# A change to a kernel

A Trainium2 kernel in Tile. Each change is traced through the code before it is run; then its result is given, and at the end why.

## The inputs

From the reference program:

~~~python
D_MODEL = 1024
BATCH = 1
SEQ = 1024
DEPTH = 1
CHUNK = 64
Q_BLOCK = 128
PLE_DIM = 256
EPS = 1e-6
ROPE_THETA = 500000.0
RET_HEADS = 8
RET_DK = 64
RET_DV = 64
RET_THETA = 10000.0
RET_W = RET_HEADS * RET_DV
DSA_HEADS = 8
DSA_HEAD_DIM = 64
DSA_ROPE = DSA_HEAD_DIM // 4
DSA_NOPE = DSA_HEAD_DIM - DSA_ROPE
DSA_LATENT = 128
DSA_VDIM = 64
DSA_W = DSA_HEADS * DSA_VDIM
TOPK_MAX = 256
IDX_HEADS = 8
IDX_DIM = 32
IDX_ROPE = IDX_DIM // 4
MIX_W = RET_W + DSA_W
IN_SPLITS = (RET_HEADS * RET_DK, RET_HEADS * RET_DK, RET_W, RET_W,
             DSA_HEADS * DSA_HEAD_DIM, DSA_LATENT, DSA_ROPE, DSA_W,
             IDX_HEADS * IDX_DIM, IDX_DIM, IDX_HEADS)
IN_WIDTH = sum(IN_SPLITS)
kernel_name = "hybrid_retention_dsa_block"
_first_inputs = setup_inputs
_narrow_inputs = setup_inputs
_drawn_inputs = setup_inputs
def setup_inputs(seed: int = 0) -> dict:
    key = jax.random.key(seed)
    ks = jax.random.split(key, 13)
    f32 = jnp.float32
    def normal(k, shape, scale):
        return jax.random.normal(k, shape, f32) * scale
    def gain(k, shape):
        return 1.0 + 0.01 * jax.random.normal(k, shape, f32)
    return {
        "x": normal(ks[0], (BATCH, SEQ, D_MODEL), 1.0),
        "p": normal(ks[1], (DEPTH, BATCH, SEQ, PLE_DIM), 1.0),
        "positions": jnp.arange(SEQ, dtype=jnp.int32),
        "norm_mix": gain(ks[2], (DEPTH, D_MODEL)),
        "w_in": normal(ks[3], (DEPTH, D_MODEL, IN_WIDTH), D_MODEL ** -0.5),
        "ret_norm": gain(ks[4], (DEPTH, RET_W)),
        "kv_norm": gain(ks[5], (DEPTH, DSA_LATENT)),
        "w_uk": normal(ks[6], (DEPTH, DSA_HEADS, DSA_NOPE, DSA_LATENT), DSA_NOPE ** -0.5),
        "w_uv": normal(ks[7], (DEPTH, DSA_HEADS, DSA_LATENT, DSA_VDIM), DSA_LATENT ** -0.5),
        "w_out": normal(ks[8], (DEPTH, MIX_W, D_MODEL), MIX_W ** -0.5),
        "norm_ple": gain(ks[9], (DEPTH, D_MODEL)),
        "w_ple_gate": normal(ks[10], (DEPTH, D_MODEL, D_MODEL), D_MODEL ** -0.5),
        "w_ple_proj": normal(ks[11], (DEPTH, PLE_DIM, D_MODEL), PLE_DIM ** -0.5),
        "norm_final": gain(ks[12], (D_MODEL,)),
    }
def setup_inputs(seed=0):
    import zlib
    import numpy as np
    out = dict(_first_inputs(seed))
    spreads = {}
    factors = {}
    for name, (base, spread) in spreads.items():
        noise = np.random.default_rng([zlib.crc32(name.encode()), seed]).standard_normal(out[name].shape)
        drawn = base * np.exp(spread * noise) if base else spread * noise
        out[name] = jnp.asarray(drawn.astype(out[name].dtype))
    for name, factor in factors.items():
        out[name] = (out[name] * factor).astype(out[name].dtype)
    return out
def setup_inputs(seed=0):
    out = dict(_narrow_inputs(seed))
    wider = {'norm_mix': 6.57, 'ret_norm': 12.0, 'kv_norm': 12.0, 'norm_ple': 12.0, 'norm_final': 6.5}
    for name, times in wider.items():
        mean = out[name].mean()
        out[name] = (mean + times * (out[name] - mean)).astype(out[name].dtype)
    return out
def setup_inputs(seed=0):
    import zlib
    import numpy as np
    out = dict(_drawn_inputs(seed))
    spreads = {}
    factors = {'kv_norm': 3.049, 'norm_ple': 2.753}
    for name, (base, spread) in spreads.items():
        noise = np.random.default_rng([zlib.crc32(name.encode()), seed]).standard_normal(out[name].shape)
        drawn = base * np.exp(spread * noise) if base else spread * noise
        out[name] = jnp.asarray(drawn.astype(out[name].dtype))
    for name, factor in factors.items():
        out[name] = (out[name] * factor).astype(out[name].dtype)
    return out
~~~

## The kernel

This version passes the check below. Parts that the changes do not touch are left out, as marked.

~~~python
import math
from contextlib import ExitStack
import numpy as np
import concourse.bass as bass
import concourse.tile as tile
from concourse import mybir
F32 = mybir.dt.float32
FR = mybir.dt.float32r
BF = mybir.dt.bfloat16
I32 = mybir.dt.int32
U16 = mybir.dt.uint16
I16 = mybir.dt.int16
AF = mybir.ActivationFunctionType
OP = mybir.AluOpType
AX = mybir.AxisListType
PSUM = bass.MemoryType.PSUM
DRAM = bass.MemoryType.DRAM
S = 1024
D = 1024
NT = 8
EPS = 1e-6
MAGIC = 12582912.0
def _cody():
    c1 = 6.28125
    r = 2.0 * math.pi - c1
    c2 = float((np.array([r], np.float32).view(np.uint32) & np.uint32(0xFFFF8000)).view(np.float32)[0])
    c3 = float(np.float32(r - c2))
    return c1, c2, c3
CODY = _cody()
PI_LO = float(np.nextafter(np.float32(math.pi), np.float32(0)))
O_RQ, O_RK, O_RV, O_RG, O_DQ, O_DC, O_DPE, O_DG, O_IQ, O_IK, O_IW = (
    0, 512, 1024, 1536, 2048, 2560, 2688, 2704, 3216, 3472, 3504)
GAM = [1.0 - 2.0 ** (-5 - h) for h in range(8)]
CI = 0
CV = CI + 128
CG = CV + 16
CM = CG + 2048
CE = CM + 1024
CF = CE + 128
CN = CF + 128
WK = 9
TI = [7, 6, 4, 2, 3, 5]
OFF = [64 * i * (i + 1) for i in range(NT + 1)]
NSC = OFF[NT]
# ... lines 45 to 75 left out
def columns():
# ... lines 77 to 88 left out
    for g in range(4):
        for half in range(2):
            blocks.append(np.concatenate([O_RQ + 64 * (2 * g + h) + 32 * half + np.arange(32) for h in range(2)]
                                         + [O_RK + 64 * (2 * g + h) + 32 * half + np.arange(32) for h in range(2)]))
    blocks += [O_DC + np.arange(128)] + q + [i1]
    return p1, np.stack(blocks)
def take(w, cols):
    wz = np.concatenate([w, np.zeros((w.shape[0], 1), w.dtype)], 1)
    return wz[:, np.where(cols < 0, w.shape[1], cols)]
# ... lines 98 to 109 left out
    o["pT"] = c(a["p"][0, 0].T)
    o["pos"] = c(a["positions"].reshape(1, S))
    o["w_p1"] = c(take(w, p1).reshape(8, 128, 384))
    o["w_t"] = c(take(w, blocks.ravel()).reshape(2, 4, 128, 13, 128).transpose(3, 0, 2, 1, 4))
    n = np.concatenate([np.arange(O_RV, O_RV + 512), np.arange(O_RG, O_RG + 512), np.arange(O_DG, O_DG + 512)])
    o["w_n"] = c(take(w, n).reshape(4, 2, 128, 6, 256).transpose(3, 0, 2, 1, 4))
    uk = a["w_uk"][0]
    ukz = np.zeros((8, 128, 128), uk.dtype)
    ukz[:, :, 16:64] = uk.transpose(0, 2, 1)
    ukz[:, :, 80:128] = uk.transpose(0, 2, 1)
    o["w_uk"] = c(ukz.transpose(1, 0, 2))
    o["w_uv"] = c(a["w_uv"][0].transpose(1, 0, 2).reshape(128, 512))
    o["w_out"] = c(a["w_out"][0].reshape(8, 128, 1024))
    o["w_gate"] = c(a["w_ple_gate"][0].reshape(8, 128, 1024))
    o["w_ple"] = c(a["w_ple_proj"][0].reshape(2, 128, 1024))
    o["vecs"] = c(np.concatenate([a["norm_mix"][0].reshape(8, 128).T, a["norm_ple"][0].reshape(8, 128).T,
                                  a["kv_norm"][0].reshape(1, 128).T], 1))
    o["ret_norm"] = c(a["ret_norm"].reshape(1, 512))
    o["norm_final"] = c(a["norm_final"].reshape(1, 1024))
    o["cst"] = consts()
    return o
def body(nc, tc, ap, dbg=None):
    with ExitStack() as ctx:
        _body(ctx, nc, tc, ap, dbg or {})
def _body(ctx, nc, tc, ap, dbg):
    V, A, G, T, Y = nc.vector, nc.scalar, nc.gpsimd, nc.tensor, nc.sync
    def f(t):
        return t.bitcast(F32)
    def pool(name, **kw):
        return tc.tile_pool(name=name, bufs=kw.pop("bufs", 1), reuse_waits="tile", **kw)
    def out_dbg(name, src):
        if name in dbg:
            Y.dma_start(dbg[name], src)
    def rows_to_all(src, n):
        return bass.AP(tensor=src.tensor, offset=src.offset, ap=[[0, 128], [1, n]])
    cpool = ctx.enter_context(pool("consts"))
    dram = ctx.enter_context(tc.tile_pool(name="dram", bufs=1, space=DRAM))
    tiny = ctx.enter_context(pool("tiny", bufs=2))
    mid = ctx.enter_context(ExitStack())
    mpool = mid.enter_context(pool("mid"))
    cst = cpool.tile([128, CG], F32, name="cst")
    vecs = cpool.tile([128, 17], F32, name="vecs")
    same = cpool.tile([128, 128], F32, name="same")
    rstd = cpool.tile([128, NT], F32, name="rstd")
    wi = mpool.tile([128, NT, 8], F32, name="wi")
    bias = mpool.tile([128, NSC], BF, name="bias")
    ones1 = cpool.tile([128, 1], F32, name="ones1")
    mhalf = cpool.tile([128, 16], F32, name="mhalf")
    ident = cst[:, CI:CI + 128]
    G.memset(mhalf, -0.5)
    V.memset(ones1, 1.0)
    d_kp = dram.tile([2, 16, S], F32, name="d_kp")
    d_ik = dram.tile([2, 32, S], F32, name="d_ik")
    d_iq = dram.tile([2, 32, 8, S], F32, name="d_iq")
    d_qs = dram.tile([2, 64, 8, S], F32, name="d_qs")
    d_f = [dram.tile([128, 2, S], F32, name=f"d_f{g}") for g in range(4)]
    d_v = [dram.tile([128, NT, 128], F32, name=f"d_v{g}") for g in range(4)]
    d_g = [dram.tile([128, NT, 128], F32, name=f"d_g{g}") for g in range(4)]
    d_dg = dram.tile([128, NT, 512], F32, name="d_dg")
    d_mix = dram.tile([NT, 128, 1024], F32, name="d_mix")
    d_xa = dram.tile([NT, 128, 1024], F32, name="d_xa")
    d_pp = dram.tile([NT, 128, 1024], F32, name="d_pp")
    d_xb = dram.tile([NT, 128, 1024], F32, name="d_xb")
    ps = ctx.enter_context(ExitStack())
    psA = ps.enter_context(pool("psA", space=PSUM))
    def big():
        return psA.tile([128, S], F32, name="big", bufs=2)
    def nb(tag="nb"):
        return psA.tile([128, 512], F32, name=tag, bufs=2)
# ... lines 179 to 181 left out
    xhi = [xpool.tile([128, S], FR, name=f"xhi{k}") for k in range(NT)]
    xlo = [xpool.tile([128, S], FR, name=f"xlo{k}") for k in range(NT)]
    def load_w(src, b):
        n = 512 // b * b
        raw = wpool.tile([128, 512], F32, name="wraw", bufs=4)[:, :n].rearrange("p (a b) -> p a b", b=b)
        Y.dma_start(raw, src)
        hi = wpool.tile([128, 512], FR, name="whi", bufs=6)[:, :n].rearrange("p (a b) -> p a b", b=b)
        lo = wpool.tile([128, 512], FR, name="wlo", bufs=6)[:, :n].rearrange("p (a b) -> p a b", b=b)
        A.activation(hi, raw, AF.Copy)
        G.tensor_tensor(out=lo, in0=raw, in1=f(hi), op=OP.subtract)
        return hi, lo
    rt = ctx.enter_context(ExitStack())
    rpool = rt.enter_context(pool("rot"))
    rstd_b = rpool.tile([128, S], F32, name="rstd_b")
    retn_b = rpool.tile([128, 512], F32, name="retn_b")
    wk_ = rt.enter_context(pool("work", bufs=WK))
    def wk(name, dt=F32):
        return wk_.tile([128, 1024], dt, name=name, tag="wk")
    def split(src, name, lo_engine=None):
        hi, lo = wk(name + "h", FR), wk(name + "l", FR)
        A.activation(hi, src, AF.Copy)
        (lo_engine or G).tensor_tensor(out=lo, in0=src, in1=f(hi), op=OP.subtract)
        return hi, lo
    p1 = ctx.enter_context(ExitStack())
    p1p = p1.enter_context(pool("p1"))
    acc = p1p.tile([128, S], F32, name="acc")
    def pair(name, dt=F32):
        return p1p.tile([128, 2, S], dt, name=name, tag="pair", bufs=3)
    raws = [pair("xraw") for k in range(NT // 2)]
    def load_x(k):
        raw = raws[k // 2][:, k % 2]
        g = vecs[:, k:k + 1]
        cuts = (slice(0, 512), slice(512, 1024)) if k == 0 else (slice(0, S),)
        for c in cuts:
            A.dma_start(raw[:, c], ap["xT"][128 * k:128 * k + 128, c])
        for c in cuts:
            A.activation(xhi[k][:, c], raw[:, c], AF.Copy, scale=g)
            V.scalar_tensor_tensor(xlo[k][:, c], raw[:, c], g, f(xhi[k])[:, c], op0=OP.mult, op1=OP.subtract)
    def add_squares(k):
        raw = raws[k // 2][:, k % 2]
        if k == 0:
            A.activation(acc, raw, AF.Square)
        else:
            A.activation(raw, raw, AF.Square)
            V.tensor_tensor(out=acc, in0=acc, in1=raw, op=OP.add)
    w1 = []
    zero = p1p.tile([128, 512], BF, name="zero")
# ... lines 229 to 231 left out
    for n in range(11):
        T.matmul(warm, zero[:, :128], zero, start=True, stop=True)
    posi = p1p.tile([128, S], I32, name="posi")
    for k in range(NT):
        w1.append(load_w(ap["w_p1"][k][:, None], 384))
        if k == 0:
            Y.dma_start(vecs, ap["vecs"])
        load_x(k)
        if k == 2:
            Y.dma_start(cst, ap["cst"][:, :CG])
            Y.dma_start(posi, rows_to_all(ap["pos"], S))
        if k > 0:
            add_squares(k - 1)
    add_squares(NT - 1)
    Y.dma_start(same, ap["cst"][:, CF:CN])
    Y.dma_start(retn_b, rows_to_all(ap["ret_norm"], 512))
    P1 = [big(), big()]
    PI = [[nb(), nb()]]
    for k in range(NT):
        hi, lo = w1[k]
        for blk in range(3):
            wh, wl = (t[:, 0, 128 * blk:128 * blk + 128] for t in (hi, lo))
            for h in range(2):
                sl = slice(512 * h, 512 * h + 512)
                o = P1[h][:, 512 * blk:512 * blk + 512] if blk < 2 else PI[0][h]
                T.matmul(o, wh, xhi[k][:, sl], start=k == 0, stop=False)
                T.matmul(o, wh, xlo[k][:, sl], start=False, stop=False)
                T.matmul(o, wl, xhi[k][:, sl], start=False, stop=k == 7)
    def t_block(b, outs):
        ws = [load_w(ap["w_t"][b, kg], 128) for kg in range(2)]
        for h in range(2):
            sl = slice(512 * h, 512 * h + 512)
            for k in range(NT):
                wh, wl = (t[:, k % 4] for t in ws[k // 4])
                T.matmul(outs[h], wh, xhi[k][:, sl], start=k == 0, stop=False)
                T.matmul(outs[h], wh, xlo[k][:, sl], start=False, stop=False)
                T.matmul(outs[h], wl, xhi[k][:, sl], start=False, stop=k == 7)
    def rsqrt(out, ssum, n, w):
        a = tiny.tile([128, 16], F32, name="rs_a")[:, :w]
        y = tiny.tile([128, 16], F32, name="rs_y")[:, :w]
        z = tiny.tile([128, 16], F32, name="rs_z")[:, :w]
        V.tensor_scalar(a, ssum, 1.0 / n, EPS, op0=OP.mult, op1=OP.add)
        G.tensor_tensor(out=y, in0=a, in1=mhalf[:, :w], op=OP.pow)
        V.tensor_tensor(out=z, in0=y, in1=y, op=OP.mult)
        V.tensor_tensor(out=z, in0=z, in1=a, op=OP.mult)
        V.tensor_scalar(z, z, -0.5, 1.5, op0=OP.mult, op1=OP.add)
        V.tensor_tensor(out=out, in0=y, in1=z, op=OP.mult)
    cosr = rpool.tile([128, S], F32, name="cosr")
    sinr = rpool.tile([128, S], F32, name="sinr")
    cosx = wk("cosx")
    sinx = wk("sinx")
    def angles(col, cos_t):
        V.tensor_scalar(cos_t, posi, cst[:, CV + col:CV + col + 1], None, op0=OP.mult)
    def tables(cos_t, sin_t):
        ang, kk = cos_t, sin_t
        V.tensor_scalar(kk, ang, 1.0 / (2.0 * math.pi), MAGIC, op0=OP.mult, op1=OP.add)
        V.tensor_scalar(kk, kk, -MAGIC, None, op0=OP.add)
        for c in CODY:
            V.scalar_tensor_tensor(ang, kk, -c, ang, op0=OP.mult, op1=OP.add)
        V.tensor_scalar(ang, ang, PI_LO, -PI_LO, op0=OP.min, op1=OP.max)
        A.activation(sin_t, ang, AF.Sin)
        A.activation(cos_t, ang, AF.Sin, scale=0.5)
        A.activation(cos_t, cos_t, AF.Square)
        V.tensor_scalar(cos_t, cos_t, -2.0, 1.0, op0=OP.mult, op1=OP.add)
    angles(1, cosx)
    tables(cosx, sinx)
    angles(0, cosr)
    def spread(dst, col):
        for h in range(2):
            pr = nb("ib")
            for j in range(4):
                T.matmul(pr[:, 128 * j:128 * j + 128], col[:, 4 * h + j:4 * h + j + 1].to_broadcast([128, 128]), ident,
                         start=True, stop=True)
            A.activation(dst[:, 512 * h:512 * h + 512], pr, AF.Copy)
    def evacuate(b):
        it = wk("it")
        for h in range(2):
            A.activation(it[:, 512 * h:512 * h + 512], PI[b][h], AF.Copy)
        return it
    pss = nb("ib")
    for j in range(NT):
        T.matmul(pss[:, j:j + 1], acc[:, 128 * j:128 * j + 128], ones1, start=True, stop=True)
    rsqrt(rstd, pss[:, :NT], D, NT)
    spread(rstd_b, rstd)
    for t in (cosx, sinx):
        V.tensor_tensor(out=t, in0=t, in1=rstd_b, op=OP.mult)
    it0 = evacuate(0)
    PI.append([nb("ib"), nb("ib")])
    t_block(12, PI[1])
    it1 = evacuate(1)
    def two(t):
        return t.rearrange("p (x t) -> p x t", x=2)
    def rotate(pab, cos_t, sin_t, h):
        sl = slice(512 * h, 512 * h + 512)
        ma, mb = wk("ma"), wk("mb")
        p2, a2, b2 = two(pab), two(ma), two(mb)
        V.tensor_tensor(out=a2, in0=p2, in1=cos_t[:, None, sl].to_broadcast([128, 2, 512]), op=OP.mult)
        V.scalar_tensor_tensor(b2[:, 0], p2[:, 1], -1.0, sin_t[:, sl], op0=OP.mult, op1=OP.mult)
        V.tensor_tensor(out=b2[:, 1], in0=p2[:, 0], in1=sin_t[:, sl], op=OP.mult)
        return ma, mb
    def put_plain(b, it):
        V.tensor_tensor(out=it, in0=it, in1=rstd_b, op=OP.mult)
        hi, lo = split(it, "i")
        j0, nj = (8, 16) if b == 0 else (24, 8)
        for n, t in enumerate((hi, lo)):
            Y.dma_start(d_iq[n, j0:j0 + nj].rearrange("j h t -> (j h) t"), f(t)[:8 * nj])
            if b == 1:
                Y.dma_start(d_ik[n, 8:32], f(t)[64:88])
    put_plain(0, it0)
    xo, xs = pair("xo"), [pair(f"xs{n}", FR) for n in range(2)]
    for h in range(2):
        sl = slice(512 * h, 512 * h + 512)
        ma, mb = rotate(P1[h], cosx, sinx, h)
        V.tensor_tensor(out=xo[:, :, sl], in0=two(ma), in1=two(mb), op=OP.add)
        A.activation(xs[0][:, :, sl], xo[:, :, sl], AF.Copy)
        (V if h else G).tensor_tensor(out=xs[1][:, :, sl], in0=xo[:, :, sl], in1=f(xs[0])[:, :, sl], op=OP.subtract)
        pw = big()
        for j in range(4):
# ... lines 350 to 362 left out
    p1.close()
    out_dbg("wi", wi)
    SL = {i: slice(OFF[i], OFF[i + 1]) for i in range(NT)}
    tk = ctx.enter_context(ExitStack())
    sc = tk.enter_context(pool("scores")).tile([128, NSC - OFF[2]], F32, name="sc")
    tkp = tk.enter_context(pool("topk"))
    ix = ctx.enter_context(ExitStack())
    ixp = ix.enter_context(pool("idx"))
    ks = ixp.tile([96, S], FR, name="ks")
    for n, lk in enumerate((0, 0, 1)):
        Y.dma_start(f(ks)[32 * n:32 * n + 32], d_ik[lk])
    for i in TI:
        w = 128 * (i + 1)
        qs = ixp.tile([96, 8, 128], FR, name="qs", bufs=2)
        tsl = slice(128 * i, 128 * i + 128)
        Y.dma_start(f(qs)[0:64], d_iq[:, :, :, tsl].rearrange("n r h t -> (n r) h t"))
        Y.dma_start(f(qs)[64:96], d_iq[0, :, :, tsl])
        so = OFF[i] - OFF[2]
        dst = sc[:, so:so + w]
        for h in range(8):
            rel = wk("rel")
            if h % 4 > 1 if w <= 512 else h % 3 > 1:
                pbs = [(c0, min(w, c0 + 512), nb("ib")) for c0 in range(0, w, 512)]
            else:
                pbs = [(0, w, big())]
            for b0, b1, pb in pbs:
                for c0 in range(b0, b1, 512):
                    c1 = min(b1, c0 + 512)
                    T.matmul(pb[:, c0 - b0:c1 - b0], qs[:, h], ks[:, c0:c1], start=True, stop=True)
                A.activation(rel[:, b0:b1], pb[:, :b1 - b0], AF.Relu, scale=32.0 ** -0.5)
            if h == 0:
                V.tensor_scalar(dst, rel[:, :w], wi[:, i, 0:1], 0.0, op0=OP.mult, op1=OP.add)
            else:
                V.scalar_tensor_tensor(dst, rel[:, :w], wi[:, i, h:h + 1], dst, op0=OP.mult, op1=OP.add)
        V.memset(sc[0:64, so + w - 64:so + w], -3.0e38)
    ix.close()
    out_dbg("sc", sc)
    def n_chunk(c, func, place=nb):
        ws = [load_w(ap["w_n"][c, kg], 256) for kg in range(4)]
        for tg in range(2):
            for a in range(4):
                j = 4 * tg + a
                if a % 2 == 0:
                    pb = place().rearrange("p (a b) -> p a b", b=256)
                    st = wpool.tile([128, 2, 256], F32, name="nst", bufs=3)
                tsl = slice(128 * j, 128 * j + 128)
                for k in range(NT):
                    wh, wl = (t[:, k % 2] for t in ws[k // 2])
                    T.matmul(pb[:, a % 2], xhi[k][:, tsl], wh, start=k == 0, stop=False)
                    T.matmul(pb[:, a % 2], xhi[k][:, tsl], wl, start=False, stop=False)
                    T.matmul(pb[:, a % 2], xlo[k][:, tsl], wh, start=False, stop=k == 7)
                A.activation(st[:, a % 2], pb[:, a % 2], func, scale=rstd[:, j:j + 1])
                if a % 2 == 0:
                    continue
                if c < 2:
                    s3 = st.rearrange("p a (h d) -> p (a h) d", d=64)
                    mean = tiny.tile([128, 8], F32, name="mean")
                    V.tensor_reduce(mean, s3, AX.X, OP.add)
                    V.tensor_scalar(mean, mean, 1.0 / 64.0, None, op0=OP.mult)
                    G.tensor_tensor(out=s3, in0=s3, in1=mean[:, :, None].to_broadcast([128, 8, 64]), op=OP.subtract)
                elif c < 4:
                    G.tensor_tensor(out=st, in0=st, in1=retn_b[:, None, 256 * (c - 2):256 * (c - 2) + 256]
                                    .to_broadcast([128, 2, 256]), op=OP.mult)
                if c < 4:
                    for a2 in range(2):
                        dst = d_v[2 * c + a2] if c < 2 else d_g[2 * (c - 2) + a2]
                        Y.dma_start(dst[:, j - 1:j + 1], st.rearrange("p a (g c) -> g p a c", g=2)[a2])
                else:
                    A.dma_start(d_dg[:, j - 1:j + 1, 256 * (c - 4):256 * (c - 4) + 256], st)
    for c, func in ((2, AF.Silu), (3, AF.Silu), (0, AF.Copy), (1, AF.Copy)):
        n_chunk(c, func)
    for g in range(4):
        gam = wk("gam")[:, :512]
        Y.dma_start(gam, ap["cst"][:, CG + 512 * g:CG + 512 * g + 512])
        cg, sg = wk("cg"), wk("sg")
        for t, src in ((cg, cosr), (sg, sinr)):
            G.tensor_tensor(out=two(t), in0=two(src), in1=gam[:, None].to_broadcast([128, 2, 512]), op=OP.mult)
        pb = [big(), big()]
        for x2 in range(2):
            t_block(2 * g + x2, [pb[h][:, 512 * x2:512 * x2 + 512] for h in range(2)])
        for h in range(2):
            ma, mb = rotate(pb[h], cg, sg, h)
            o = wk("o")
            G.tensor_tensor(out=o, in0=ma, in1=mb, op=OP.add)
            Y.dma_start(d_f[g][:, :, 512 * h:512 * h + 512], two(o))
    ck = ctx.enter_context(ExitStack())
    ckp = ck.enter_context(pool("latent"))
    ckh, ckl = ckp.tile([128, S], FR, name="ckh"), ckp.tile([128, S], FR, name="ckl")
    pc = [nb("ib"), nb("ib")]
    t_block(8, pc)
    cr, cq = wk("cr"), wk("cq")
    for h in range(2):
        sl = slice(512 * h, 512 * h + 512)
        V.tensor_tensor(out=cr[:, sl], in0=pc[h], in1=rstd_b[:, sl], op=OP.mult)
    A.activation(cq, cr, AF.Square)
    pk = nb("ib")
    for j in range(NT):
        T.matmul(pk[:, j:j + 1], cq[:, 128 * j:128 * j + 128], ones1, start=True, stop=True)
    rkv = cpool.tile([128, NT], F32, name="rkv")
    rsqrt(rkv, pk[:, :NT], 128, NT)
    def q_block(b):
        pq = big() if b == 1 else None
        pq = [pq[:, 512 * h:512 * h + 512] for h in range(2)] if b == 1 else [nb(), nb()]
        t_block(9 + b, pq)
        q = wk("q")
        for h in range(2):
            sl = slice(512 * h, 512 * h + 512)
            V.tensor_tensor(out=q[:, sl], in0=pq[h], in1=rstd_b[:, sl], op=OP.mult)
        hi, lo = split(q, "q")
        for n, t in enumerate((hi, lo)):
            Y.dma_start(d_qs[n, 16 + 16 * b:32 + 16 * b].rearrange("j h t -> (j h) t"), f(t))
    q_block(0)
    spread(cq, rkv)
    V.scalar_tensor_tensor(cr, cr, vecs[:, 16:17], cq, op0=OP.mult, op1=OP.mult)
    q_block(1)
    A.activation(ckh, cr, AF.Copy)
    G.tensor_tensor(out=ckl, in0=cr, in1=f(ckh), op=OP.subtract)
    q_block(2)
    ps.close()
    psC = ps.enter_context(pool("psC", space=PSUM))
    def banks(**n):
        free = iter(range(8))
        return {k: [f"b{next(free)}" for _ in range(v)] for k, v in n.items()}
    places = banks(lg=2, rb=2, oo=1, tp=1, ra=2)
    turns = dict.fromkeys(places, 0)
    def bank(name):
        turns[name] += 1
        tags = places[name]
        return psC.tile([128, 512], F32, name=name, tag=tags[turns[name] % len(tags)])
    for c in (4, 5):
        n_chunk(c, AF.Silu, lambda: bank(("lg", "rb")[turns["lg"] > turns["rb"]]))
    def small_w(src, name):
        raw = wpool.tile([128, 512], F32, name="wraw", bufs=4)
        hi = ckp.tile([128, 512], FR, name=name + "h")
        lo = ckp.tile([128, 512], FR, name=name + "l")
        Y.dma_start(raw, src)
        A.activation(hi, raw, AF.Copy)
        G.tensor_tensor(out=lo, in0=raw, in1=f(hi), op=OP.subtract)
        return hi, lo
    uvh, uvl = small_w(ap["w_uv"], "uv")
    uk = [small_w(ap["w_uk"][:, 4 * n:4 * n + 4].rearrange("p h d -> p (h d)"), f"uk{n}") for n in range(2)]
    sel = ckp.tile([128, 128], FR, name="sel")
    selr = wpool.tile([128, 512], F32, name="wraw", bufs=4)[:, :128]
    kps = ckp.tile([128, S], FR, name="kps")
# ... lines 507 to 510 left out
    key = tkp.tile([128, NSC - OFF[2]], I16, name="key")
    place = key.bitcast(U16)
    KS = {i: slice(OFF[i] - OFF[2], OFF[i + 1] - OFF[2]) for i in TI}
    def make_keys(i):
        w = 128 * (i + 1)
        hv = sc[:, KS[i]].bitcast(I16).rearrange("p (n two) -> p n two", two=2)
        neg = tkp.tile([128, S], I16, name="junk", bufs=1)[:, :w]
        V.tensor_scalar(neg, sc[:, KS[i]], 0.0, 32767.0, op0=OP.is_lt, op1=OP.mult)
        V.tensor_tensor(out=key[:, KS[i]], in0=hv[:, :, 1], in1=neg, op=OP.bitwise_xor)
    class Rows:
        def __init__(self, tiles, name, scalar):
            self.tiles, self.name, self.scalar, self.n = tiles, name, scalar, len(tiles)
            if scalar:
                self.off = tkp.tile([128, self.n], F32, name=name + "off")
                for n, i in enumerate(tiles):
                    G.memset(self.off[:, n:n + 1], 128.0 * (i + 1) - 511.0)
        def small(self, name, dt=F32, bufs=2):
            return tkp.tile([128, self.n], dt, name=self.name + name, bufs=bufs)
        def start(self, at):
            self.thr = self.small("thr")
            G.memset(self.thr, -at if self.scalar else at)
        def count(self, src, thr, op):
            cnt = self.small("cnt")
            for n, i in enumerate(self.tiles):
                junk = tkp.tile([128, S], F32, name="res")[:, :128 * (i + 1)]
                V.tensor_scalar(junk, src[:, KS[i]], thr[:, n:n + 1], 0.0, op0=op, op1=OP.add,
                                accum_out=cnt[:, n:n + 1])
            return cnt
        def bit(self, src, bit):
# ... lines 540 to 546 left out
            else:
                cnt, sg = self.small("cnt"), self.small("sg")
                for n, i in enumerate(self.tiles):
                    junk = tkp.tile([128, S], BF, name="ajunk", bufs=1)
# ... lines 551 to 557 left out
        def found(self, dt):
            v = self.small("v", dt, 1)
            V.tensor_scalar(v, self.thr, -1.0 if self.scalar else 1.0, None, op0=OP.mult)
            return v
        def narrow(self):
# ... lines 563 to 575 left out
            for n, i in enumerate(self.tiles):
                r = tkp.tile([128, S], F32, name="res")[:, :128 * (i + 1)]
# ... lines 578 to 580 left out
        def choose(self):
# ... lines 582 to 586 left out
            for n, i in enumerate(self.tiles):
                w = 128 * (i + 1)
                cum = tkp.tile([128, S], F32, name="res")[:, :w]
                eq = tkp.tile([128, S], BF, name="junk", bufs=1)[:, :w]
# ... lines 591 to 595 left out
        def steps(self):
            for i in self.tiles:
                make_keys(i)
            for src, at, after in ((key, -0.5, self.narrow), (place, 32767.5, self.choose)):
                self.start(at)
                for bit in range(15, -1, -1):
                    self.bit(src, bit)
                    yield
                after()
                yield
    onV, onA = Rows([2, 3, 5], "a", False).steps(), Rows([7, 6, 4], "c", True).steps()
    for _ in zip(onV, onA):
        pass
# ... lines 609 to 615 left out
    def kv_tile(name):
        return dk_.tile([128, S], FR, name=name, tag="kv", bufs=16)
    KK = [kv_tile(f"kk{h}") for h in range(8)]
    VD = [kv_tile(f"vd{j}").rearrange("p (h l d) -> p h l d", l=2, d=64) for j in range(NT)]
    prep_at = ("lg", "rb", "lg", "rb")
    def prep_v(j):
        vd = VD[j]
        pv = bank(prep_at[j % 4])
        tsl = slice(128 * j, 128 * j + 128)
        T.matmul(pv, ckh[:, tsl], uvh, start=True, stop=False)
        T.matmul(pv, ckh[:, tsl], uvl, start=False, stop=False)
        T.matmul(pv, ckl[:, tsl], uvh, start=False, stop=True)
        pv4 = pv.rearrange("p (a d) -> p a d", d=64)
        A.activation(vd[:, :, 0], pv4, AF.Copy)
        V.tensor_tensor(out=vd[:, :, 1], in0=pv4, in1=f(vd)[:, :, 0], op=OP.subtract)
    def prep_k(h):
        ukh, ukl = (t[:, 128 * (h % 4):128 * (h % 4) + 128] for t in uk[h // 4])
        for n in range(2):
            sl = slice(512 * n, 512 * n + 512)
            kk = KK[h][:, sl]
            pk = bank(prep_at[(2 * h + n) % 4])
            T.matmul(pk, ukh, ckh[:, sl], start=True, stop=False)
            T.matmul(pk, ukh, ckl[:, sl], start=False, stop=False)
            T.matmul(pk, ukl, ckh[:, sl], start=False, stop=False)
            T.matmul(pk, sel, kps[:, sl], start=False, stop=True)
            A.activation(kk, pk, AF.Copy)
            r = slice(64, 128) if h < 4 else slice(0, 64)
            V.tensor_tensor(out=kk[r], in0=pk[r], in1=f(kk)[r], op=OP.subtract)
    for j in range(NT):
        prep_v(j)
# ... lines 646 to 654 left out
    def r4(shape, name):
        return ra_.tile(shape, FR, name=name, tag="r4", bufs=6)
    def w2(shape, name):
        return rp_.tile(shape, FR, name=name, tag="w2")
    def s4(shape, name):
        return ra_.tile(shape, FR, name=name, tag="s4", bufs=6)
    states, halves = {}, {}
    qzs, kks = [], []
    with tc.high_priority(800):
        for b in range(2):
            qzs.append([r4([128, 4, 2, 128], f"qz{b}{n}") for n in range(2)])
            kks.append(r4([128, 2, 512], f"kk_{b}"))
            for t in qzs[b]:
                G.memset(f(t), 0.0)
    def retention_load(g, hf):
        ts = slice(512 * hf, 512 * hf + 512)
        kk, qz = kks[hf], qzs[hf]
        mk = rp_.tile([128, 2, 128], F32, name="mk")
# ... lines 673 to 678 left out
        gt = rp_.tile([128, 4, 128], F32, name="gt")
        Y.dma_start(gt, d_g[g][:, 4 * hf:4 * hf + 4])
        halves[g, hf] = dict(kk=kk, qz=qz, mk=mk, qk=qk, vt=vt, gt=gt)
    def retention_split(g, hf):
        kk, qz, qk = (halves[g, hf][n] for n in ("kk", "qz", "qk"))
        A.activation(kk[:, 0], qk[:, 1], AF.Copy)
        G.tensor_tensor(out=kk[:, 1], in0=qk[:, 1], in1=f(kk)[:, 0], op=OP.subtract)
        for h in range(2):
            r = slice(64 * h, 64 * h + 64)
            q = qk[r, 0].rearrange("p (c t) -> p c t", t=128)
            A.activation(qz[0][r, :, h], q, AF.Copy)
            V.tensor_tensor(out=qz[1][r, :, h], in0=q, in1=f(qz[0])[r, :, h], op=OP.subtract)
    def retention_states(g, hf):
        u = halves[g, hf]
        n = 4 - hf
        pk = bank("rb")
        for c in range(n):
            T.transpose(pk[:, 128 * c:128 * c + 128], u["qk"][:, 1, 128 * c:128 * c + 128], ident)
        kt = raw_.tile([128, 4, 128], F32, name="kt", tag="twr")
        A.activation(kt.rearrange("p c d -> p (c d)")[:, :128 * n], pk[:, :128 * n], AF.Copy)
        kv = bank("ra").rearrange("p (c d) -> p c d", d=128)
        for c in range(n):
            T.matmul(kv[:, c], kt[:, c], u["vt"][:, c], start=True, stop=True)
        x = rp_.tile([128, 4, 128], F32, name="x")
        V.tensor_tensor(out=x[:, :n], in0=kv[:, :n], in1=same[:, None].to_broadcast([128, n, 128]), op=OP.mult)
        first = states[g][:, 3] if hf else None
        for c in range(n):
            prev = x[:, c - 1] if c else first
            if prev is not None:
                G.tensor_tensor(out=x[:, c], in0=x[:, c], in1=prev, op=OP.add)
# ... lines 709 to 712 left out
    def retention_scores(g, hf, p):
# ... lines 714 to 718 left out
        for n in range(2):
            c = 2 * p + n
            sl = slice(128 * c, 128 * c + 128)
            o = pm[:, 256 * n:256 * n + 256]
            T.matmul(o, kh[:, sl], qh[:, c].rearrange("p h t -> p (h t)"), start=True, stop=False)
            T.matmul(o, kh[:, sl], ql[:, c].rearrange("p h t -> p (h t)"), start=False, stop=False)
            T.matmul(o, kl[:, sl], qh[:, c].rearrange("p h t -> p (h t)"), start=False, stop=True)
        V.tensor_tensor(out=u["s"][:, p].rearrange("p (c t) -> p c t", t=256), in0=pm.rearrange("p (c t) -> p c t", t=256),
                        in1=u["mk"].rearrange("p h t -> p (h t)")[:, None].to_broadcast([128, 2, 256]), op=OP.mult)
    def retention_heads(g, hf):
        u = halves[g, hf]
        u["o"] = bank("ra")
        for c, x in enumerate(u["x"]):
            sl = slice(128 * c, 128 * c + 128)
            if x is not None:
                T.matmul(u["o"][:, sl], u["qk"][:, 0, sl], x, start=True, stop=False)
            for h in range(2):
                o = slice(sl.start + 64 * h, sl.start + 64 * h + 64)
                so = 256 * (c % 2) + 128 * h
                T.matmul(u["o"][:, o], u["s"][:, c // 2, so:so + 128], u["vt"][:, c, 64 * h:64 * h + 64],
                         start=x is None, stop=x is None or h == 1)
    def retention_out(g, hf):
        u = halves[g, hf]
        gt = u["gt"]
        og = rp_.tile([128, 8, 64], F32, name="og")
        A.activation(og.rearrange("p a d -> p (a d)"), u["o"], AF.Copy)
        sq = raw_.tile([128, 8, 64], F32, name="sq", tag="twr")
        A.activation(sq, og, AF.Square)
        vs = tiny.tile([128, 8], F32, name="vs")
        V.tensor_reduce(vs, sq, AX.X, OP.add)
        rv = tiny.tile([128, 8], F32, name="rv")
# ... lines 750 to 755 left out
    def lg_tile():
        return bank("lg")
    blocks = {}
    def start_block(i):
        tsl = slice(256 * i, 256 * i + 256)
        q = []
        for hh in range(4):
            if hh % 2 == 0:
                ql = dq_.tile([128, 4, 256], FR, name="ql")
                for n in range(2):
                    Y.dma_start(f(ql)[64 * n:64 * n + 64], d_qs[1, :, 2 * hh:2 * hh + 4, tsl])
            t = dq_.tile([128, 2, 256], FR, name="qh", bufs=6)
            for n in range(2):
                Y.dma_start(f(t)[64 * n:64 * n + 64], d_qs[0, :, 2 * hh:2 * hh + 2, tsl])
            q += [(t[:, k], ql[:, 2 * (hh % 2) + k]) for k in range(2)]
        od = dw_.tile([128, 2, 8, 64], F32, name="od", bufs=2)
        den = tiny.tile([128, 2, 8], F32, name="den")
        blocks[i] = q, od, den
    def attend(i, h):
        q, od, den = blocks[i]
        q, ql = q[h]
        mxv = tiny.tile([128, 4], F32, name="mxv")
        pt = []
        for a in range(2):
            j = 2 * i + a
            w = 128 * (j + 1)
            tsl = slice(128 * a, 128 * a + 128)
            lm = dw_.tile([128, S], F32, name="lm", bufs=4)
            mx = mxv[:, a:a + 1]
            part = mxv[:, 2 + a:3 + a]
            for n, c0 in enumerate(range(0, w, 512)):
                c1 = min(w, c0 + 512)
                kk = KK[h][:, 512 * n:512 * n + 512]
                lg = lg_tile()[:, :c1 - c0]
                T.matmul(lg, q[:, tsl], kk[:, :c1 - c0], start=True, stop=False)
                T.matmul(lg, ql[:, tsl], kk[:, :c1 - c0], start=False, stop=True)
                V.tensor_tensor_reduce(out=lm[:, c0:c1], in0=lg, in1=bias[:, OFF[j] + c0:OFF[j] + c1], scale=1.0,
                                       scalar=-3.0e38 if c0 == 0 else part, op0=OP.add, op1=OP.max,
                                       accum_out=part if c1 < w else mx)
            V.tensor_scalar(mx, mx, -0.125, None, op0=OP.mult)
            A.activation(lm[:, :w], lm[:, :w], AF.Exp, bias=mx, scale=0.125, accum_out=den[:, a, h:h + 1])
            pt.append(lm)
        if i < 1:
            by_token(i, h, pt, od)
        else:
            by_dim(i, h, pt, od)
    def key_chunks(pt, s0, last, split):
# ... lines 803 to 805 left out
        for s in (s0, s0 + 1):
            ks_ = slice(128 * s, 128 * s + 128)
            c0 = o
            for a in range(2):
                if last and s == s0 + 1 and a == 0:
                    continue
                T.transpose(tp[:, o:o + 128], pt[a][:, ks_], ident)
                o += 128
            cols.append((s, c0, o))
        t2 = dw_.tile([128, 2, 512], FR, name="t2")
        th, tl_ = t2[:, 0], t2[:, 1]
        if split:
            A.activation(th[:, :o], tp[:, :o], AF.Copy)
            V.tensor_tensor(out=tl_[:, :o], in0=tp[:, :o], in1=f(th)[:, :o], op=OP.subtract)
        else:
            th = f(t2)[:, s0 // 2 % 2]
            A.activation(th[:, :o], tp[:, :o], AF.Copy)
        return [(s, c0, c1, th, tl_) for s, c0, c1 in cols]
    def by_token(i, h, pt, od):
        ot = bank("oo")[:, :256].rearrange("p (a c) -> p a c", a=2)
        cols = [x for s0 in range(0, 2 * i + 2, 2) for x in key_chunks(pt, s0, s0 == 2 * i, False)]
        for a in range(2):
            mms = []
            for s, c0, c1, th, tl_ in cols:
                if s > 2 * i + a:
                    continue
                c = slice(c1 - 256 + 128 * a, c1 - 128 + 128 * a)
                mms += [(th[:, c], s)]
            for n, (t, s) in enumerate(mms):
                T.matmul(ot[:, a], t, f(VD[s])[:, h].rearrange("p l d -> p (l d)"), start=n == 0, stop=n == len(mms) - 1)
        V.tensor_reduce(od[:, :, h], ot.rearrange("p a (l d) -> p a d l", l=2), AX.X, OP.add)
    def by_dim(i, h, pt, od):
        ot = bank("oo")[:, :256]
        n_s = 2 * i + 2
        for s0 in range(0, n_s, 2):
            for s, c0, c1, th, tl_ in key_chunks(pt, s0, s0 == 2 * i, True):
                q0 = 256 - (c1 - c0)
                v2 = VD[s][:, h].rearrange("p l d -> p (l d)")
                end = s == n_s - 1
                T.matmul(ot[:, q0:], v2, th[:, c0:c1], start=s == 0, stop=False, skip_group_check=end)
                T.matmul(ot[:, q0:], v2, tl_[:, c0:c1], start=False, stop=s >= n_s - 2, skip_group_check=end)
        os_ = dw_.tile([128, 512], F32, name="os")[:, :256]
        A.activation(os_, ot, AF.Copy)
# ... lines 849 to 852 left out
    def end_block(i, eng):
        q, od, den = blocks[i]
        gd = raw_.tile([128, 2, 512], F32, name="gd", tag="twr")
        Y.dma_start(gd, d_dg[:, 2 * i:2 * i + 2])
        rd = tiny.tile([128, 2, 8], F32, name="rd")
# ... lines 858 to 880 left out
    def attend_at(i, h):
        with tc.high_priority((300, 600, 600, 600)[i]):
            attend(i, h)
    def prep_w(src, alloc, name, col=None):
        hi, lo = alloc([128, 1024], name + "h"), alloc([128, 1024], name + "l")
        raw = raw_.tile([128, 1024], F32, name="twr")
        Y.dma_start(raw, src)
        if col is not None:
            V.tensor_scalar(raw, raw, col, None, op0=OP.mult)
        A.activation(hi, raw, AF.Copy)
        G.tensor_tensor(out=lo, in0=raw, in1=f(hi), op=OP.subtract)
        return hi, lo
    def prep_wo(k, alloc):
        return prep_w(ap["w_out"][k], alloc, f"wo{k}")
    def prep_gate(k, alloc):
        return prep_w(ap["w_gate"][k], alloc, f"wg{k}", vecs[:, 8 + k:9 + k])
# ... lines 897 to 904 left out
    for i in range(2):
        for n in range(8):
# ... lines 907 to 909 left out
            if 8 * i + n == 12:
                wr.append(prep_wo(0, w2))
            if n == 7:
                start_block(i + 1)
        end_block(i, G)
    def kv4(shape, name):
        return kv_tile(name)
    def project(src, ws, base, dst):
        mr = rp_.tile([128, 512], F32, name="mr", tag="gt")
        Y.dma_start(mr, src)
        project_tile(mr, ws, base, dst)
    def project_tile(mr, ws, base, dst):
# ... lines 922 to 924 left out
        hi = rp_.tile([128, 512], FR, name="mTh", tag="og")
        lo = rp_.tile([128, 512], FR, name="mTl", tag="og")
        A.activation(hi, pt, AF.Copy)
        V.tensor_tensor(out=lo, in0=pt, in1=f(hi), op=OP.subtract)
        xt = raw_.tile([128, D], F32, name="xt", tag="twr")
        Y.dma_start(xt, base)
        for nh in range(2):
            sl = slice(512 * nh, 512 * nh + 512)
            po = bank("rb")
            for k in range(4):
                ks_ = slice(128 * k, 128 * k + 128)
                wh, wl = ws[k]
                T.matmul(po, hi[:, ks_], wh[:, sl], start=k == 0, stop=False)
                T.matmul(po, hi[:, ks_], wl[:, sl], start=False, stop=False)
                T.matmul(po, lo[:, ks_], wh[:, sl], start=False, stop=k == 3)
            V.tensor_tensor(out=xt[:, sl], in0=po, in1=xt[:, sl], op=OP.add)
        Y.dma_start(dst, xt)
# ... lines 942 to 944 left out
    def per_layer(j):
        pr = rp_.tile([128, 2, 128], F32, name="pr", tag="gt")
        Y.dma_start(pr, ap["pT"][:, 128 * j:128 * j + 128].rearrange("(k p) t -> p k t", p=128))
        p2 = rp_.tile([128, 2, 2, 128], FR, name="p2", tag="og")
        A.activation(p2[:, 0], pr, AF.Copy)
        G.tensor_tensor(out=p2[:, 1], in0=pr, in1=f(p2)[:, 0], op=OP.subtract)
        xt = raw_.tile([128, D], F32, name="xt", tag="twr")
        for nh in range(2):
            sl = slice(512 * nh, 512 * nh + 512)
            po = bank("rb")
            for k in range(2):
                wh, wl = wp[k]
                T.matmul(po, p2[:, 0, k], wh[:, sl], start=k == 0, stop=False)
                T.matmul(po, p2[:, 0, k], wl[:, sl], start=False, stop=False)
                T.matmul(po, p2[:, 1, k], wh[:, sl], start=False, stop=k == 1)
            A.activation(xt[:, sl], po, AF.Copy)
        Y.dma_start(d_pp[j], xt)
    for n in range(8):
# ... lines 963 to 965 left out
        if n in (1, 2, 3):
            wd.append(prep_wo(4 + len(wd), s4))
        if n == 5:
            start_block(3)
    end_block(2, G)
    wd.append(prep_wo(7, r4))
    wp += [prep_w(ap["w_ple"][k], r4, f"wp{k}") for k in range(2)]
    gates = (2, 2, 4, 5, 7)
    done = 0
    for h in range(8):
        attend_at(3, h)
        for n, at in enumerate(gates):
            if at == h:
                k = (0, 4, 1, 2, 3)[n]
                with tc.high_priority(0):
                    wg[k] = prep_gate(k, w2 if k == 4 else kv4)
        if h > 1:
            with tc.high_priority(50):
# ... lines 984 to 994 left out
    def gemm(po, hi, lo, ws, cuts):
        n = len(ws)
        for k in range(n):
            wh, wl = ws[k]
            for m, (a, b) in enumerate(((hi[k], wh), (hi[k], wl), (lo[k], wh))):
                for c in cuts:
                    T.matmul(po[c.start // 512][:, c.start % 512:c.start % 512 + c.stop - c.start], a, b[:, c],
                             start=k == 0 and m == 0, stop=k == n - 1 and m == 2)
    def tail_in(j):
        xt = dw_.tile([128, D], F32, name="xt", tag="lm", bufs=4)
        Y.dma_start(xt, d_xb[j])
        sq = dw_.tile([128, D], F32, name="sqx", tag="od")
        s1 = tiny.tile([128, 1], F32, name="s1")
        A.activation(sq, xt, AF.Square, accum_out=s1)
        r1 = tiny.tile([128, 1], F32, name="r1")
        rsqrt(r1, s1, D, 1)
        V.tensor_scalar(r1, r1, 0.5, None, op0=OP.mult)
        pp = raw_.tile([128, D], F32, name="pp", tag="twr")
        Y.dma_start(pp, d_pp[j])
        hi, lo = [], []
        for q in range(2):
# ... lines 1016 to 1018 left out
            x2 = (dw_.tile([128, 2, 512], FR, name="xT", tag="t2") if q else
                  dq_.tile([128, 2, 512], FR, name="xT", tag="ql"))
            A.activation(x2[:, 0], pt, AF.Copy)
            V.tensor_tensor(out=x2[:, 1], in0=pt, in1=f(x2)[:, 0], op=OP.subtract)
            for k in range(4):
                hi.append(x2[:, 0, 128 * k:128 * k + 128])
                lo.append(x2[:, 1, 128 * k:128 * k + 128])
        return xt, sq, r1, pp, hi, lo
    def tail_out(j, xt, sq, r1, pp, hi, lo):
        end = j == NT - 1
        pg = [bank("rb" if j % 2 else "lg") for nh in range(2)]
        cuts = [slice(0, 512), slice(512, 1024)]
        s1 = tiny.tile([128, 3], F32, name="s2")
        if end:
            cuts = [slice(0, 512), slice(512, 768), slice(768, 1024)]
            pg.append(bank("lg"))
        else:
            gemm(pg, hi, lo, [wg[k] for k in range(8)], cuts)
        for n, c in enumerate(cuts):
# ... lines 1038 to 1043 left out
            A.activation(sq[:, c], xt[:, c], AF.Square, accum_out=s1[:, n:n + 1])
            if end and n < 2:
                V.tensor_tensor(out=xt[:, c], in0=xt[:, c], in1=nf_b[:, c], op=OP.mult)
        r2 = tiny.tile([128, 1], F32, name="r2")
# ... lines 1048 to 1060 left out
    for j in range(NT):
        after = tail_in(j + 1) if j + 1 < NT else None
        tail_out(j, *ready)
        ready = after
def kernel(**inputs):
# ... lines 1066 to 1070 left out
    for name, a in arrays.items():
        ap[name] = nc.dram_tensor("in_" + name, a.shape, mybir.dt.from_np(a.dtype), kind="ExternalInput").ap()
    ap["out"] = nc.dram_tensor("out", (S, D), F32, kind="ExternalOutput").ap()
    with tile.TileContext(nc, schedule_with_timeline_sim=True) as tc:
        body(nc, tc, ap)
    r = run_bass_kernel_spmd(nc, [{"in_" + k: v for k, v in arrays.items()}], core_ids=[0])
    return r.results[0]["out"].reshape(1, S, D)
~~~

## The check

Each version is built for the chip and then run in the instruction-level simulator with its race detector on. The run must end, and the outputs must be finite and agree with the reference within bounds. A version can fail by a data race, a semaphore race, a deadlock, NaN or inf, wrong values, a read of memory that it has not written, or a refusal by the build. The simulator fills memory that was never written with NaN and refuses most reads of bytes that still belong to an earlier tile. Tile gives a tile its slot at its first write; tiles of one tag take their slots in the order in which the code first writes them, while other ready work may be reordered; a deadlock over slots is found when the kernel is built.

## Change 1, to the kernel above

~~~diff
--- before.py
+++ after.py
@@ -135,6 +135,14 @@
     V, A, G, T, Y = nc.vector, nc.scalar, nc.gpsimd, nc.tensor, nc.sync
     def f(t):
         return t.bitcast(F32)
+    marks = {}
+    def behind(ins, mark):
+        marks.setdefault(mark, []).append(ins)
+    def mark(name, ins):
+        for x in marks.pop(name, []):
+            tc.add_manual_dep(x.ins if hasattr(x, "ins") else x, (ins.ins if hasattr(ins, "ins") else ins).name,
+                              mybir.DependencyInfo(mybir.DependencyClass.NoSync, mybir.DependencyReason.DATA),
+                              reason="order of issue")
     def pool(name, **kw):
         return tc.tile_pool(name=name, bufs=kw.pop("bufs", 1), reuse_waits="tile", **kw)
     def out_dbg(name, src):
@@ -265,7 +273,9 @@
                 wh, wl = (t[:, k % 4] for t in ws[k // 4])
                 T.matmul(outs[h], wh, xhi[k][:, sl], start=k == 0, stop=False)
                 T.matmul(outs[h], wh, xlo[k][:, sl], start=False, stop=False)
-                T.matmul(outs[h], wl, xhi[k][:, sl], start=False, stop=k == 7)
+                last = T.matmul(outs[h], wl, xhi[k][:, sl], start=False, stop=k == 7)
+            if h == 0:
+                mark(f"block {b}", last)
     def rsqrt(out, ssum, n, w):
         a = tiny.tile([128, 16], F32, name="rs_a")[:, :w]
         y = tiny.tile([128, 16], F32, name="rs_y")[:, :w]
@@ -308,14 +318,14 @@
         for h in range(2):
             A.activation(it[:, 512 * h:512 * h + 512], PI[b][h], AF.Copy)
         return it
+    it0 = evacuate(0)
     pss = nb("ib")
     for j in range(NT):
-        T.matmul(pss[:, j:j + 1], acc[:, 128 * j:128 * j + 128], ones1, start=True, stop=True)
+        behind(T.matmul(pss[:, j:j + 1], acc[:, 128 * j:128 * j + 128], ones1, start=True, stop=True), "never")
     rsqrt(rstd, pss[:, :NT], D, NT)
     spread(rstd_b, rstd)
     for t in (cosx, sinx):
         V.tensor_tensor(out=t, in0=t, in1=rstd_b, op=OP.mult)
-    it0 = evacuate(0)
     PI.append([nb("ib"), nb("ib")])
     t_block(12, PI[1])
     it1 = evacuate(1)
@@ -388,7 +398,9 @@
             for b0, b1, pb in pbs:
                 for c0 in range(b0, b1, 512):
                     c1 = min(b1, c0 + 512)
-                    T.matmul(pb[:, c0 - b0:c1 - b0], qs[:, h], ks[:, c0:c1], start=True, stop=True)
+                    m = T.matmul(pb[:, c0 - b0:c1 - b0], qs[:, h], ks[:, c0:c1], start=True, stop=True)
+                    if i == TI[0] and h == 0:
+                        behind(m, "chunk 3 tile 2")
                 A.activation(rel[:, b0:b1], pb[:, :b1 - b0], AF.Relu, scale=32.0 ** -0.5)
             if h == 0:
                 V.tensor_scalar(dst, rel[:, :w], wi[:, i, 0:1], 0.0, op0=OP.mult, op1=OP.add)
@@ -410,7 +422,8 @@
                     wh, wl = (t[:, k % 2] for t in ws[k // 2])
                     T.matmul(pb[:, a % 2], xhi[k][:, tsl], wh, start=k == 0, stop=False)
                     T.matmul(pb[:, a % 2], xhi[k][:, tsl], wl, start=False, stop=False)
-                    T.matmul(pb[:, a % 2], xlo[k][:, tsl], wh, start=False, stop=k == 7)
+                    last = T.matmul(pb[:, a % 2], xlo[k][:, tsl], wh, start=False, stop=k == 7)
+                mark(f"chunk {c} tile {j}", last)
                 A.activation(st[:, a % 2], pb[:, a % 2], func, scale=rstd[:, j:j + 1])
                 if a % 2 == 0:
                     continue
@@ -457,7 +470,7 @@
     A.activation(cq, cr, AF.Square)
     pk = nb("ib")
     for j in range(NT):
-        T.matmul(pk[:, j:j + 1], cq[:, 128 * j:128 * j + 128], ones1, start=True, stop=True)
+        behind(T.matmul(pk[:, j:j + 1], cq[:, 128 * j:128 * j + 128], ones1, start=True, stop=True), "never")
     rkv = cpool.tile([128, NT], F32, name="rkv")
     rsqrt(rkv, pk[:, :NT], 128, NT)
     def q_block(b):
~~~

### Trace

1. The diff, hunk by hunk.
- Hunk 1 adds the dict `marks` and the helpers `behind` and `mark`. `mark` pops the stored instructions of a name and calls `tc.add_manual_dep` for each, class `NoSync`, reason `DATA`.
- Hunk 2 keeps the last matmul of each `k` loop in `t_block` as `last` and calls `mark(f"block {b}", last)` after `h == 0`.
- Hunk 3 moves `it0 = evacuate(0)` above `pss = nb("ib")`. It touches work tag "wk" (`WK = 9` slots) and the PSUM tiles `PI[0]` (tag "nb"). The `pss` matmuls are stored under "never".
- Hunk 4 stores the score matmuls of `i == TI[0]`, `h == 0` under "chunk 3 tile 2". They touch `qs`, `ks` and a `big()` tile.
- Hunk 5 calls `mark(f"chunk {c} tile {j}", last)` after each `k` loop of `n_chunk`.
- Hunk 6 stores the `pk` matmuls under "never".

2. Which edges are really drawn? Names stored by `behind`: "never" and "chunk 3 tile 2". Names popped by `mark`: "block 12", "block 0" to "block 7", "block 8", "block 9" to "block 11", and "chunk c tile j" for c in 2, 3, 0, 1, 4, 5 and j in 0..7. Every "block" pop returns the default `[]`. "never" is never popped, so hunks 2 and 6 and the wrap in hunk 3 add no edge; the matmuls inside them keep their operands and flags. One pop finds entries: c = 3, j = 2.

3. What is stored under that name? `TI[0]` is 7, so `w = 128 * 8 = 1024`. The test `h % 4 > 1 if w <= 512 else h % 3 > 1` takes the second branch; for h = 0 it is `0 > 1`, false, so `pbs = [(0, 1024, big())]`. The inner loop runs c0 = 0 and c0 = 512: two matmuls, A0 into `pb[:, 0:512]` and A1 into `pb[:, 512:1024]`, the two banks of one "big" slot. The marked instruction L is the last matmul of `n_chunk(3, AF.Silu)` at tg = 0, a = 2, k = 7, writing `pb[:, 0]` of an "nb" tile. The score loop stands above the `n_chunk` calls in the code, so both entries are stored before the pop.

4. Is the call legal? `tc.add_manual_dep` takes an instruction, the name of a second instruction, a `DependencyInfo` and a reason. The call passes those four in that order. Whether the object returned by `T.matmul` carries `.ins` is not printed; `hasattr` covers both cases. Both ends are TensorE instructions. The Trainium skill, "TensorE: Matmul & The Clock Gate", states that matmuls start and end in program order, so a queue-order edge with no semaphore suffices to hold them in sequence. No existing dependency is removed by adding it.

5. Which way does the edge point? The argument names read from `x` to `ins`, which would make L follow A0 and A1: program order, no cycle by itself. The helper name `behind` suggests the other intent, A0 and A1 issued behind L, so that chunks 2 and 3 fill TensorE while `qs` and `ks` travel through DRAM. The related facility `tc.issue_after(ins)` adds an edge "to `ins` from each instruction" that must queue behind it, which matches this second reading: `x` depends on `ins`. Both readings are tested below.

6. Reading one, L after A0 and A1. A0 needs `ks`, `qs` and a "big" slot, all produced by earlier code that passes today. Can that earlier code need a slot held by chunk work before L? Chunk 2 and 3 use "nb", "wraw", "whi", "wlo", "nst". First writes within a tag keep code order, so chunk tiles cannot take a slot ahead of an earlier-written tile of the same tag. The wait ends once A1 issues.

7. Reading two, A0 and A1 after L. The question: does anything L needs wait on the scores? L's needs, by tag:
- "nb", `bufs=2`: `PI[0]` takes both slots first (possibly `warm` before; lines 229 to 231 are left out). `evacuate(0)` frees them. The score loop uses only `big()` and `nb("ib")`, never "nb". Chunk 2 takes four "nb" tiles (a = 0, 2 for tg = 0, 1); chunk 3 takes a fifth for j = 0, 1 and a sixth for j = 2, 3. Each is released by `A.activation(st[:, a % 2], pb[:, a % 2], func, scale=rstd[:, j:j + 1])`, which needs `rstd` only.
- "whi"/"wlo", `bufs=6`: eight `w1` loads, two for `t_block(12)`, four for chunk 2, four for chunk 3. Chunk 3's tiles 15 to 18 take slots freed by earlier matmuls; chunk 2's four are released when its tg = 1 loop ends, ahead of L. The score loop calls no `load_w`.
- "nst", `bufs=3`: released by `G.tensor_tensor` with `retn_b` and the DMA to `d_g`. Neither reads `sc` or `rel`.
- "wk": `n_chunk` never calls `wk`. "mean" is used only for `c < 2`.
No tag is shared between the score loop and chunks 2 and 3, and `wpool` is open from the first `load_w`, before `p1.close()`. The cycle does not close in the printed lines. Lines 350 to 362 are left out; they precede both ends of the edge.

8. Do later users of the delayed scores block L? Work after the scores on "big", "ib" and "wk" (the `g` loop, `t_block(8, pc)`) also comes after chunk 3 in the code, and L reads none of it. Under reading two the `rel` tiles are merely written later.

9. The moved `evacuate(0)`. It reads `PI[0][0]` and `PI[0][1]`, whose groups end at `stop=k == 7` in the `P1` loop above the new position, so the read follows its writers. It writes a fresh `wk("it")`, first read in `put_plain(0, it0)`. Does the "wk" order change? Before: `cosx`, `sinx`, `it0`, `it1`. Both `cosx` and `sinx` are first written in `angles(1, cosx)` and `tables`, above the new position; the skipped lines `rsqrt`, `spread` and the multiply loop create no "wk" tile. The order and the count against 9 slots stay as they were.

10. Its neighbours on ScalarE: the `Sin`/`Square` of `tables` before, the copies of `spread` after. `spread` reads `pr` of tag "ib", other banks than the "nb" tiles; the `pss` matmuls write "ib" while ScalarE reads "nb". PSUM use stays 2×2 + 2 + 2 = 8 banks. `it0` does not depend on `rstd_b` until `put_plain`, which still follows `spread`.

11. Weighing. Arithmetic is untouched, the move keeps every tag order, and exactly two edges are added. The riskiest item is the edge between A0/A1 and L, whose fault would be a slot deadlock at build. It is closed by the score loop's `pbs` lines, which allocate only `big()` and `nb("ib")` while `n_chunk` defaults to `place=nb` with tag "nb". The forecast is a pass, with a deadlock as the residual risk.

Verdict before the run: it passes the check (chance of passing: 82 in 100).

### Result

The version passed the check.

## Why change 1 passed

A near version deadlocked:

~~~text
DeadlockException: Deadlock detected!
Tile whi_1154 (needed by I-1156, InstActivation from kernel.py::198) is waiting for a slot of tag 'whi' (without tag= or offset=, a tile's tag is its name) of pool 'w' (bufs=6); all of that tag's slots are held by whi_452, whi_458, whi_910, whi_916, whi_922, whi_928.
Tile nb_1042 (needed by I-1044, InstMatmult from kernel.py::423) is waiting for a slot of tag 'nb' (without tag= or offset=, a tile's tag is its name) of pool 'psA' (bufs=2); all of that tag's slots are held by nb_932, nb_987.
[cut]
~~~

From that version to this one:

~~~diff
--- before.py
+++ after.py
@@ -322,5 +322,5 @@
     pss = nb("ib")
     for j in range(NT):
-        behind(T.matmul(pss[:, j:j + 1], acc[:, 128 * j:128 * j + 128], ones1, start=True, stop=True), "chunk 2 tile 1")
+        behind(T.matmul(pss[:, j:j + 1], acc[:, 128 * j:128 * j + 128], ones1, start=True, stop=True), "never")
     rsqrt(rstd, pss[:, :NT], D, NT)
     spread(rstd_b, rstd)
@@ -401,5 +401,5 @@
                     m = T.matmul(pb[:, c0 - b0:c1 - b0], qs[:, h], ks[:, c0:c1], start=True, stop=True)
                     if i == TI[0] and h == 0:
-                        behind(m, "never")
+                        behind(m, "chunk 3 tile 2")
                 A.activation(rel[:, b0:b1], pb[:, :b1 - b0], AF.Relu, scale=32.0 ** -0.5)
             if h == 0:
~~~

`mark` can only break the kernel through a cycle. The near version fixes the edge's direction: stored instructions wait for the marked matmul, since the other direction could not deadlock here: `pss` needs nothing from chunk 2. So nothing stored may feed that matmul.

Storing `pss` under `"chunk 2 tile 1"` broke this. `rstd` comes from `pss`, and tile 0's `A.activation(st[:, a % 2], pb[:, a % 2], func, scale=rstd[:, j:j + 1])` needs `rstd`. Tile 1 writes `pb[:, 1]` in the same 512-column bank. The Trainium skill, "PSUM — Partial Sum Buffer", says two engines must be kept apart per bank and quadrant, even on disjoint columns, and Tile serializes any two engines' accesses to one bank within a tensor, so tile 1 waits for that activation. That closes the cycle.

The cut message names only slot waiters. `nb_932` and `nb_987` are likely chunk 2's first two tiles, unreleased without `rstd`. The six `whi` holders are likely two from `t_block(12, PI[1])` and four from chunk 2.

These `n_chunk` lines also stand in the passing kernel, where `pss` waits on no chunk. Here `"never"` is never popped, which keeps it so. The two live edges delay two score matmuls. Chunks 2 and 3 read neither `rel` nor `sc`, and use tag "nb" where the score loop uses "big" and "ib". A chip run: not run.

The trace in hindsight. Step 7 decided it: under the reading in which the score matmuls queue behind chunk 3 tile 2, it found no shared tag and no read of `sc` or `rel`. Step 2 supplied the other half, that "never" is not popped.

The near deadlock settles step 5's doubt in favour of reading two. The pass settles step 4's doubt about the call's form, and step 11's residual deadlock. Step 7 rested on left-out lines for `warm`, the opening of `wpool` and lines 350 to 362. It also checked slots without listing the same-bank wait of `pb[:, 1]` on the activation of `pb[:, 0]`, which is harmless here because `rstd` waits on no score.

To carry over. When a manual edge queues earlier-written matmuls behind a later one, list everything the later one waits for, including tag slots and another engine's read of the same PSUM bank. Check that none of it waits on the delayed matmuls.
